# A change to a kernel

A Trainium2 kernel in raw Bass. Each change is traced through the code before it is run; then its result is given, and at the end why.

## The inputs

From the reference program:

~~~python
D_MODEL = 2048
BATCH = 1
SEQ = 256
DEPTH = 1
CONV_DIM = D_MODEL
CONV_WIDTH = 3
GDN_K_HEADS = 16
GDN_V_HEADS = 32
GDN_K_DIM = D_MODEL // GDN_K_HEADS
GDN_V_DIM = D_MODEL // GDN_V_HEADS
GDN_QK_WIDTH = GDN_K_HEADS * GDN_K_DIM
GDN_V_WIDTH = GDN_V_HEADS * GDN_V_DIM
GDN_CONV_WIDTH = 4
GDN_CHUNK = 64
FOX_HEADS = 16
FOX_DIM = D_MODEL // FOX_HEADS
FOX_WIDTH = FOX_HEADS * FOX_DIM
Q_BLOCK = 128
D_FF = 4 * D_MODEL
LN_EPS = 1e-5
NORM_EPS = 1e-6
DEEPNORM_ALPHA = (2 * DEPTH) ** 0.25
DEEPNORM_BETA = (8 * DEPTH) ** -0.25
SPLIT_SIZES = (CONV_DIM, CONV_DIM, CONV_DIM,
               GDN_QK_WIDTH, GDN_QK_WIDTH, GDN_V_WIDTH, GDN_V_WIDTH,
               GDN_V_HEADS, GDN_V_HEADS,
               FOX_WIDTH, FOX_WIDTH, FOX_WIDTH, FOX_HEADS,
               D_MODEL, D_MODEL, D_MODEL)
IN_WIDTH = sum(SPLIT_SIZES)
kernel_name = 'hybrid_conv_gdn_fox_gated_merge_deepnorm_adaln'
~~~

The reference program's inputs, by name, type and shape:

~~~text
x: float32 [1, 256, 2048]
c: float32 [1, 2048]
w_ada: float32 [1, 2048, 12288]
b_ada: float32 [1, 12288]
w_in: float32 [1, 2048, 26704]
conv_w: float32 [1, 3, 2048]
gdn_conv_w: float32 [1, 4, 6144]
gdn_a_log: float32 [1, 32]
gdn_dt_bias: float32 [1, 32]
gdn_norm_w: float32 [1, 64]
fox_f_bias: float32 [1, 16]
w_branch_a: float32 [1, 2048, 2048]
w_branch_b: float32 [1, 2048, 2048]
w_branch_c: float32 [1, 2048, 2048]
w_o: float32 [1, 2048, 2048]
ln1_g: float32 [1, 2048]
ln1_b: float32 [1, 2048]
w_ff1: float32 [1, 2048, 8192]
w_ff2: float32 [1, 8192, 2048]
ln2_g: float32 [1, 2048]
ln2_b: float32 [1, 2048]
~~~

## The kernel

This version passes the check below. Parts that the changes do not touch are left out, as marked.

~~~python
import concourse.bass as bass
from concourse import mybir
from contextlib import ExitStack
import math
F32 = mybir.dt.float32
F32R = mybir.dt.float32r
ALU = mybir.AluOpType
ACT = mybir.ActivationFunctionType
P = 128
S = 256
MT = S // P
D = 2048
KT = D // P
NC = 512
NCH = D // NC
BPC = NC // P
UK = 2
UPJ = KT // UK
RAWS = 4
PARTS = 4
LEAD = 3
U2 = 4
DFF = 4 * D
# ... lines 24 to 32 left out
TAPS_A, TAPS_G = 3, 4
LN_EPS, NORM_EPS = 1e-5, 1e-6
LOG_TERMS = 8
ALPHA = 2.0 ** 0.25
BIG = 1e30
NMOD = 6 * NCH
NMOD_FIRST = 2 * NCH
# ... lines 40 to 51 left out
MODS = 2
MMODS = NMOD - NMOD_FIRST - MODS * NCH
MAIN_RAW = MAIN_UNITS + MODS * UPJ
MOD_AFTER = (5, 7, 9, 11, 13, 15, 18, 21, 45, 47, 49, 51, 53, 55, 57, 60)
MERGES = 3 * NCH
MERGE_UNITS = MERGES * 2 * UPJ
# ... lines 58 to 60 left out
R_MERGE = R_MAIN + NCH * MAIN_RAW
R_OUT = R_MERGE + MERGE_UNITS + MMODS * UPJ
R_FF = R_OUT + NCH * UPJ
J_MERGE = NCH * len(MAIN_JOBS)
J_OUT = J_MERGE + 3 * NCH * 2
J_FF = J_OUT + NCH
FFQ = DFF // D
FF_JOBS = 2 * NCH
# ... lines 69 to 71 left out
AT_W, AT_D = (86, 91), (88, 93)
AT_Y, AT_Z, AT_X, AT_O = (95, 102), (96, 103), (98, 105), (99, 106)
AT_KS, AT_FK = 100, 108
# ... lines 75 to 80 stand in the diff
        g, half = divmod(n, 2)
        for m in range(UPJ):
            if half == 0 and g and m == UPJ // 2:
# ... lines 84 to 103 left out
def plain_place(u):
# ... lines 105 to 107 left out
        self.sem, self.per, self.made = sem, per, 0
    def value(self, i, k):
        return i * self.per + k
class Order:
    def __init__(self, eng, sem):
        self.eng, self.sem, self.base, self.i, self.pad, self.n, self.last = eng, sem, 0, 0, 0, 0, None
    def begin(self, i, pad):
        self.i, self.pad, self.n, self.last = i, pad, 0, None
    def do(self, ins, sig=None, k=None):
        if sig is None:
            self.n += 1
            ins.then_inc(self.sem, 1)
            self.last = (self.sem, self.i * self.pad + (self.base + self.n))
        else:
            sig.made += 1
            ins.then_inc(sig.sem, 1)
            self.last = (sig.sem, sig.value(self.i, k))
    def do_count(self, ins, sem, value):
        ins.then_inc(sem, 1)
        self.last = (sem, value)
    def after(self):
        if self.last is not None:
            self.eng.wait_ge(self.last[0], self.last[1])
            self.last = None
    def end(self, passes=1):
        assert self.n <= self.pad, (self.n, self.pad)
        self.after()
        if self.n:
            self.eng.wait_ge(self.sem, self.i * self.pad + (self.base + self.n))
        if self.pad > self.n:
            self.eng.sem_inc(self.sem, self.pad - self.n)
        self.base += passes * self.pad
        self.i = 0
def layer_program(nc, x, c, w_ada, b_ada, w_in, conv_w, gdn_conv_w, gdn_a_log, gdn_dt_bias,
# ... lines 142 to 144 left out
    with ctx:
# ... lines 146 to 157 left out
        w_hi = sb("w_hi", [P, PARTS, UK, NC], F32R)
        w_lo = sb("w_lo", [P, PARTS, UK, NC], F32R)
        u_hi = sb("u_hi", [P, KT, S], F32R)
        u_lo = sb("u_lo", [P, KT, S], F32R)
# ... lines 162 to 169 left out
        FQ = sb("FQ", [P, BPC, S])
        FK = sb("FK", [P, BPC, S])
# ... lines 172 to 174 left out
        TT = sb("TT", [P, KPC, QH, P])
# ... lines 176 to 184 left out
        VB = [VC[:, h, :].rearrange("p (t r c) -> p t r c", t=MT, r=2) for h in range(KPC)]
# ... lines 186 to 214 left out
        cur_cwa = sb("cur_cwa", [P, TAPS_A, BPC])
        eps_b = sb("eps_b", [P, 3])
# ... lines 217 to 239 left out
        z_hi = sb("z_hi", [P, KT, S], F32R, at=tmp_at)
        z_lo = sb("z_lo", [P, KT, S], F32R, at=tmp_at + 16384)
        merged = sb("merged", [P, MT, D], at=tmp_at + 32768)
        sig = sb("sig", [P, MT, NC], at=tmp_at + 49152)
        gated = sb("gated", [P, MT, NC], at=tmp_at + 53248)
        x1 = sb("x1", [P, MT, D], at=y_at)
        xr = sb("xr", [P, MT, D], at=y_at + 16384)
        gate_b = sb("gate_b", [P, D], at=y_at + 32768)
        u2_ring = sb("u2_ring", [P, U2, NC], at=y_at + 32768)
        ln_g = sb("ln_g", [P, D], at=y_at + 40960)
        ln_b = sb("ln_b", [P, D], at=tmp_at + 49152)
        gate2_b = sb("gate2_b", [P, D], at=tmp_at + 32768)
        ff_part = sb("ff_part", [P, MT, NC], at=tmp_at + 32768 + 8192)
        stats = sb("stats", [P, MT, NCH, 6], at=tmp_at + 57344)
        aggr = sb("aggr", [P, MT, 2], at=tmp_at + 57344 + 256)
        rstd = sb("rstd", [P, MT], at=tmp_at + 57344 + 288)
# ... lines 256 to 259 left out
        acc = [ctx.enter_context(nc.psum_tensor(f"acc{p}", [P, MT, NC], F32)) for p in range(2)]
        bank = [ctx.enter_context(nc.psum_tensor(f"bank{p}", [P, NC], F32)) for p in range(4)]
# ... lines 262 to 264 left out
        raw_free, hi_ready, lo_ready, units_used = (
            signal(n) for n in ("raw_free", "hi_ready", "lo_ready", "units_used"))
        acc_free = [signal(f"acc_free{p}") for p in range(2)]
        own = {n: ctx.enter_context(nc.semaphore(f"{n}_order")) for n in ("act", "dve", "pool")}
        met = {n: signal(f"{n}_met") for n in ("pe", "act", "dve", "pool")}
        c_in, x_in, p_in, g_in, ws_in, ln_in, stored, slots_granted, beta_out, beta_in, decay_out = (
            signal(n) for n in ("c_in", "x_in", "p_in", "g_in", "ws_in", "ln_in", "stored", "slots_granted",
# ... lines 272 to 275 left out
        N = {}
        for name, per in dict(
# ... lines 278 to 284 stand in the diff
                d_made=4, decay_made=4, kk_done=4, low_made=4, it_masked=4, tt_zero=1, yn_zero=1,
                inv_made=1, t_turned=2 * len(LEVELS), w_done=4 * len(LEVELS), w_made=4 * len(LEVELS),
                d_done=4 * len(LEVELS), tt_made=4 * len(LEVELS), vb_made=4,
                y_done=4 * MT, yn_made=4 * MT, z_done=4 * MT, r_made=4 * MT, x_done=4 * MT, vn_made=4 * MT,
                vs_made=4, s_made=4, ks_done=4, r1_made=4, qs_made=4, in_done=4 * MT, o0_made=4, o1_made=4,
# ... lines 290 to 296 stand in the diff
                macc_full=1, mcol_full=1, mod_full=1).items():
            N[name] = signal(name, per)
# ... lines 299 to 303 left out
        w_ff1_t = w_ff1[0].rearrange("(k p) n -> p k n", p=P)
# ... lines 305 to 323 left out
        def job_wait(eng, j):
            eng.wait_ge(units_used.sem, j * UPJ + (PARTS + UPJ))
        @block.sync
        def _(sp):
            def load(r, rl, src, k0, col):
                if not isinstance(col, int):
                    col = sp.snap(col)
                if not isinstance(k0, int):
                    k0 = sp.snap(k0)
                sp.wait_ge(raw_free.sem, r + 1)
                if isinstance(r, int) and RAWS <= r < len(FIRST) + RAWS:
                    kind, n, m = FIRST[r - RAWS]
                    if kind == "m":
                        sp.wait_ge(N["raw_summed"].sem, n * UPJ + m + 1)
                sp.sem_inc(slots_granted.sem, 1)
                sp.dma_start(raw[:, rl % RAWS, :, :], src[:, bass.ds(k0, UK), bass.ds(col, NC)]
                             ).then_inc(raw_ready[rl % RAWS].sem, 16)
# ... lines 341 to 379 left out
            with sp.Fori(0, NCH // 2) as i:
                for u in range(2 * UPJ):
                    load(i * (2 * UPJ) + (R_OUT + u), u, w_o_t, UK * (u % UPJ), i * (2 * NC) + u // UPJ * NC)
            with sp.Fori(0, FFQ) as q:
                for j in range(FF_JOBS):
                    for u in range(UPJ):
                        r = q * (FF_JOBS * UPJ) + (R_FF + j * UPJ + u)
                        if j < NCH:
# ... lines 388 to 395 stand in the diff
            sp.wait_ge(stored.sem, 16 * MT)
        @block.gpsimd
        def _(pool):
            o = Order(pool, own["pool"])
            g = nc.gpsimd
            o.begin(0, 60)
            o.do(g.memset(ident[:, :], 0.0))
# ... lines 403 to 463 left out
        def _(act):
            o = Order(act, own["act"])
            a = nc.scalar
            def activate(dst, src, func, name=None, k=None, **kw):
                o.do(a.activation(dst, src, func, **kw), N[name] if name else None, k)
            def hi_unit(n, u, r, rl):
                act.wait_ge(raw_ready[rl % RAWS].sem, r)
                act.wait_ge(units_used.sem, n + 1)
                a.activation(w_hi[:, u % PARTS, :, :], raw[:, rl % RAWS, :, :], ACT.Copy).then_inc(hi_ready.sem, 1)
            def slots(i, units, unit0, raws, raw0, place, count):
                def one():
                    s = count[0]
                    count[0] += 1
                    if s % 2 and s // 2 < units:
                        u = s // 2 + LEAD
                        rl = place(u)
                        hi_unit(i * units + (unit0 + u), u, i * (16 * raws // RAWS) + 16 * ((raw0 + rl) // RAWS + 1), rl)
                def go_on(times=1):
                    for _ in range(times):
                        one()
                return go_on
# ... lines 485 to 495 left out
            act.dma_start(rows[0:TAPS_A * KT, 3, :], conv_w[0].rearrange("w (r p) -> (w r) p", p=P)).then_inc(p_in.sem, 16)
            for at, n, src in ((0, VH, gdn_a_log), (VH, VH, gdn_dt_bias), (2 * VH, FH, fox_f_bias)):
                act.dma_start(gpar[:, at:at + n], src[0].partition_broadcast(P)).then_inc(g_in.sem, 16)
            act.dma_start(norm_w[:, :], gdn_norm_w[0].partition_broadcast(P)).then_inc(g_in.sem, 16)
# ... lines 500 to 524 left out
            for group in range(FIRST_GROUPS):
                act.wait_ge(N["mod_first"].sem, group + 1)
                for g in (2 * group, 2 * group + 1):
                    k = 2 * g
                    activate(uT[:, k, :], uT[:, k, :], ACT.Identity, "u_even", g + 1,
                             scale=mod[:, KT + k:KT + k + 1], bias=mod[:, k:k + 1])
# ... lines 531 to 541 left out
            for i in range(NCH):
# ... lines 543 to 550 left out
                def take_job(i, job, dst, func=ACT.Copy):
                    job_wait(act, i * len(MAIN_JOBS) + job)
                    o.do_count(a.activation(dst, acc[job % 2][:, :, :], func),
                               acc_free[job % 2].sem, i * (len(MAIN_JOBS) // 2) + (job // 2 + 2))
                def take_last(i):
                    act.wait_ge(N["c_turned"].sem, N["c_turned"].value(i, 2))
# ... lines 557 to 566 left out
                def load_decay():
                    for t in range(MT):
                        src = decay_d[t, i * VPC:(i + 1) * VPC, :].rearrange("(h r) c -> h (r c)", r=2)
                        act.dma_start(IT[:, :, 2 * t:2 * t + 2, :].rearrange("p h r c -> p h (r c)"),
                                      src.partition_broadcast(P)).then_inc(decay_in.sem, 16)
# ... lines 572 to 574 left out
                if i:
                    to(1)
                    take_last(i - 1)
                    act.wait_ge(N["c_turned"].sem, N["c_turned"].value(i - 1, 3))
# ... lines 579 to 594 left out
                if i == 0:
# ... lines 596 to 599 left out
                    act.wait_ge(N["beta_turned"].sem, 1)
                    activate(beta_T[0:VH, :, :], bank[0][0:VH, 0:MT * P].rearrange("p (m c) -> p m c", m=MT), ACT.Copy, scale=-1.0)
                    act.wait_ge(N["sums_done"].sem, 1)
# ... lines 603 to 611 left out
                    act.wait_ge(N["decay_left"].sem, 1)
# ... lines 613 to 729 left out
                for f in range(KPC):
                    for t in range(MT):
                        s_ = SC[:, f, t * P:(1 + 2 * t) * P]
                        activate(s_, s_, ACT.Copy, *(("prob_made", 1) if (f, t) == (KPC - 1, MT - 1) else ()),
                                 scale=fmax[:, 1, MT * f + t:MT * f + t + 1])
# ... lines 735 to 742 left out
                wait("c_turned", 1)
# ... lines 744 to 749 left out
                o.end(NCH if i == NCH - 1 else 0)
            o.begin(0, 4)
            take_last(NCH - 1)
            o.end()
            meet(act, "act", 1, o)
# ... lines 755 to 760 stand in the diff
                o.begin(0, 10)
                if b:
                    job_wait(act, J_MERGE + 2 * NCH * b - 1)
                hi_split(z_hi, yT[b], "y_hi", 4 * b + 1)
                o.end()
                o.begin(0, 10)
                for i in range(NCH):
                    g = b * NCH + i
                    while count[0] < g * 4 * UPJ + KT + 1:
                        next_slot()
                    j = J_MERGE + 2 * g
# ... lines 772 to 813 stand in the diff
                next_slot = slots(i, FF_JOBS * UPJ, J_FF * UPJ, FF_JOBS * UPJ, R_FF, plain_place, count)
                if i == 0:
                    for g in range(KT // 2):
# ... lines 817 to 819 left out
                            act.wait_ge(N["u2_lo"].sem, g - U2 + 1)
                        activate(u2(g, 0), bank[k % 4][:, 0:S], ACT.Identity, "u2_even", g + 1,
# ... lines 822 to 827 stand in the diff
                    o.end()
                    o.begin(0, 60)
                for j in range(NCH):
                    while count[0] < (j + 1) * KT:
                        next_slot()
                    job_wait(act, i * FF_JOBS + (J_FF + j))
                    if j:
                        act.wait_ge(N["h_turned"].sem, N["h_turned"].value(i, j))
                    o.do_count(a.activation(stage[:, :, :], acc[j % 2][:, :, :], ACT.Relu),
                               acc_free[j % 2].sem, i * (FF_JOBS // 2) + ((J_FF + j) // 2 + 2))
# ... lines 838 to 840 left out
                    act.wait_ge(N["h_turned"].sem, N["h_turned"].value(i, j + 1))
                    for h in range(2):
# ... lines 843 to 856 stand in the diff
            o = Order(dve, own["dve"])
            v = nc.vector
            def tt(dst, in0, in1, op, name=None, k=None):
                o.do(v.tensor_tensor(dst, in0, in1, op), N[name] if name else None, k)
            def ts(dst, in0, s1, s2, op0, op1=ALU.bypass, name=None, k=None):
                o.do(v.tensor_scalar(dst, in0, s1, s2, op0, op1), N[name] if name else None, k)
            def stt(dst, in0, scalar, in1, op0, op1, name=None, k=None):
                o.do(v.scalar_tensor_tensor(dst, in0, scalar, in1, op0, op1), N[name] if name else None, k)
            def copy(dst, src, name=None, k=None):
                o.do(v.tensor_copy(dst, src), N[name] if name else None, k)
            def lo_unit(n, u, rl):
                dve.wait_ge(hi_ready.sem, n + 1)
                dve.wait_ge(units_used.sem, n + 1)
                v.tensor_tensor(w_lo[:, u % PARTS, :, :], raw[:, rl % RAWS, :, :], w_hi[:, u % PARTS, :, :],
                                ALU.subtract).then_inc(lo_ready.sem, 1)
                dve.wait_ge(lo_ready.sem, n + 1)
# ... lines 873 to 885 left out
            def slots(i, units, unit0, raws, raw0, place, count):
                def one():
                    s = count[0]
                    count[0] += 1
                    if s % 2 and s // 2 < units:
                        u = s // 2 + LEAD
                        rl = place(u)
                        lo_unit(i * units + (unit0 + u), u, rl)
                        m = mod_after(u) if place is raw_place and u < MAIN_UNITS else None
                        if place is merge_place:
                            m = merge_mod_after(u)
                            if m is not None:
                                n = m // UPJ
                                if m % UPJ == 0 and n >= 2:
                                    dve.wait_ge(N["mcol_full"].sem, n - 1)
                                rl += 1
                                mod_unit(m % UPJ, 16 * ((raw0 + rl) // RAWS + 1), rl, macc[:, n % 2, :])
                                if m % UPJ == UPJ - 1:
                                    dve.sem_inc(N["macc_full"].sem, 1)
                        elif m is not None:
                            n = m // UPJ
                            if m % UPJ == 0 and (i or n >= 2):
                                dve.wait_ge(N["mcol_done"].sem, N["mcol_done"].value(i, n - 1))
                            rl += 1
                            mod_unit(m % UPJ, i * (16 * raws // RAWS) + 16 * ((raw0 + rl) // RAWS + 1), rl, macc[:, n % 2, :])
                            if m % UPJ == UPJ - 1:
                                dve.sem_inc(N["macc_ready"].sem, 1)
                def go_on(times=1):
                    for _ in range(times):
                        one()
                return go_on
# ... lines 917 to 964 left out
            for i in range(NCH):
# ... lines 966 to 997 left out
                def small_sums():
                    dve.wait_ge(N["sums_in"].sem, 1)
# ... lines 1000 to 1013 left out
                def taps(dst, srcs, w, ntap, sig_name, sig_k, between=0, first=0):
                    for n in range(first, ntap):
                        o.after()
                        for b in range(BPC):
                            tap = ntap - 1 - n
                            last = n == ntap - 1 and b == BPC - 1
                            args = (sig_name, sig_k) if last else (None, None)
                            if n == 0:
                                ts(dst[:, b, :], srcs(b), w(b, tap), None, ALU.mult, name=args[0], k=args[1])
                            else:
                                stt(dst[:, b, n:S], srcs(b)[:, 0:S - n], w(b, tap), dst[:, b, n:S], ALU.mult, ALU.add, *args)
                        next_slot(between)
# ... lines 1026 to 1031 left out
                def make_ya(i, count):
                    dve.wait_ge(N["c_turned"].sem, N["c_turned"].value(i, 3))
# ... lines 1034 to 1051 left out
                def take_heads():
                    dve.wait_ge(N["heads_made"].sem, 1)
# ... lines 1054 to 1130 left out
                for n, l in enumerate(LEVELS):
# ... lines 1132 to 1139 left out
                    for h in range(KPC):
                        wait("d_done", 4 * n + h + 1)
                        dst = second_halves(TT[:, h, :, :], l)
# ... lines 1143 to 1147 left out
                for t in range(MT):
                    to(AT_Z[t] + 1)
                    for h in range(KPC):
                        wait("z_done", 4 * t + h + 1)
                        for r in range(2):
                            dst = VB[h][low_rows, t, r, :]
                            stt(dst, bank[h][low_rows, r_cols(3 * P, r)], cur[low_rows, 2, t, 2 * h + r:2 * h + r + 1], dst,
                                ALU.mult, ALU.add, *(("r_made", 4 * t + h + 1) if r else ()))
                    if t == 0:
# ... lines 1157 to 1162 left out
                        for h in range(KPC):
                            wait("ks_done", h + 1)
                            for r in range(2):
                                dst = VB[h][:, 1, r, :]
# ... lines 1167 to 1211 left out
                for h in range(2):
                    for q in range(2):
                        copy(yT[2][:, bass.ds(i * BPC + 2 * h + q, 1), :].rearrange("p a b -> p (a b)"), bank[2 * h + q][:, 0:S],
                             *(("yc_made", 1) if (h, q) == (1, 1) else ()))
                to(AT_CH + 1)
                wait("cc_made", 1)
                wait("c_turned", 2)
                o.after()
# ... lines 1220 to 1226 stand in the diff
            make_ya(NCH - 1, NCH)
            o.end()
            meet(dve, "dve", 1, o)
            o.begin(0, 160)
            count = [0]
            next_slot = slots(0, MERGE_UNITS, J_MERGE * UPJ, 0, R_MERGE, merge_place, count)
            def merge_to(slot):
                while count[0] < slot:
                    next_slot()
                    n, at = divmod(count[0] - 6, MERGE_COLUMNS)
                    if at == 0 and 0 < n <= MMODS or count[0] == MERGE_UNITS * UK:
                        n = n - 1 if at == 0 else MMODS - 1
# ... lines 1239 to 1250 stand in the diff
                    dve.wait_ge(acc_free[0].sem, j // 2 + 2)
                    mg = merged[:, :, i * NC:(i + 1) * NC]
                    if b:
                        o.do_count(v.tensor_tensor(gated[:, :, :], sig[:, :, :], acc[1][:, :, :], ALU.mult), acc_free[1].sem, j // 2 + 2)
                        o.after()
                        o.do_count(v.tensor_tensor(mg, mg, gated[:, :, :], ALU.add), N["merged_made"].sem, g + 1)
                    else:
                        o.do_count(v.tensor_tensor(mg, sig[:, :, :], acc[1][:, :, :], ALU.mult), acc_free[1].sem, j // 2 + 2)
# ... lines 1259 to 1268 stand in the diff
            ts(scale2, scale2, 1.0, None, ALU.add)
            o.after()
            tt(lnc[:, :, :], lnc[:, :, :], scale2.unsqueeze(1).broadcast_to([P, 2, KT]), ALU.mult)
            o.after()
            tt(lnc[:, 1, :], lnc[:, 1, :], mod[:, 3 * KT:4 * KT], ALU.add)
            o.after()
            ts(ln_g[:, :], ln_g[:, :], ALPHA, None, ALU.mult)
# ... lines 1276 to 1309 stand in the diff
            for i in range(FFQ):
                if i:
                    o.begin(i, 20)
                count = [0]
                next_slot = slots(i, FF_JOBS * UPJ, J_FF * UPJ, FF_JOBS * UPJ, R_FF, plain_place, count)
                if i == 0:
                    for g in range(KT // 2):
                        k = 2 * g + 1
                        dve.wait_ge(N["xhat_turned"].sem, k + 1)
                        if g >= U2:
                            dve.wait_ge(N["u2_lo"].sem, g - U2 + 1)
# ... lines 1321 to 1326 stand in the diff
                    o.after()
                    for n in range(2 * NCH):
                        next_slot(2)
                        cols = slice(n // 2 * NC, (n // 2 + 1) * NC)
                        if n % 2 == 0:
                            tt(xr[:, :, cols], x1[:, :, cols], ln_g[:, cols].unsqueeze(1).broadcast_to([P, MT, NC]), ALU.mult)
# ... lines 1333 to 1338 left out
                for j in range(NCH):
                    while count[0] < (j + 1) * KT:
# ... lines 1341 to 1343 left out
                    dve.wait_ge(N["h_hi"].sem, N["h_hi"].value(i, j + 1))
                    for h in range(2):
# ... lines 1346 to 1351 stand in the diff
                    cols = slice((j - NCH) * NC, (j - NCH + 1) * NC)
                    gb = gate2_b[:, cols].unsqueeze(1).broadcast_to([P, MT, NC])
                    o.after()
                    o.do_count(v.tensor_tensor(ff_part[:, :, :], acc[j % 2][:, :, :], gb, ALU.mult), acc_free[j % 2].sem,
                               i * (FF_JOBS // 2) + ((J_FF + j) // 2 + 2))
                    o.after()
                    tt(xr[:, :, cols], xr[:, :, cols], ff_part[:, :, :], ALU.add)
# ... lines 1359 to 1369 stand in the diff
            o.after()
        @block.tensor
        def _(pe):
            t_ = nc.tensor
            def mm(dst, lhsT, rhs, start=True, stop=True):
                return t_.matmul(dst, lhsT, rhs, start=start, stop=stop)
            def turn(dst, src):
                return t_.transpose(dst, src, ident[:, :])
            def k_tile(n, u, q, dst, j, left):
                k = UK * (u % UPJ) + q
                hi, lo = left
                if q == 0:
                    pe.wait_ge(lo_ready.sem, n + 1)
                if k == 0:
                    pe.wait_ge(acc_free[dst].sem, j)
                sl = u % PARTS
                for m in range(MT):
                    ms = slice(m * P, (m + 1) * P)
                    mm(acc[dst][:, m, :], hi[:, k, ms], w_hi[:, sl, q, :], k == 0, False)
                    mm(acc[dst][:, m, :], hi[:, k, ms], w_lo[:, sl, q, :], False, False)
# ... lines 1390 to 1395 stand in the diff
                    count[0] += 1
                    if s < 2 * units:
                        job = s // KT
                        k_tile(i * units + (unit0 + s // 2), s // 2, s % 2, job % 2,
                               i * (units // UPJ // 2) + (unit0 // UPJ + job) // 2 + 1, left(job, s))
                def go_on(times=1):
                    for _ in range(times):
                        one()
                return go_on
            pe.sem_inc(units_used.sem, PARTS)
            pe.sem_inc(acc_free[0].sem, 1)
            pe.sem_inc(acc_free[1].sem, 1)
# ... lines 1408 to 1425 left out
            def first_unit(n, m):
# ... lines 1427 to 1431 left out
                mm(acc[1][0:1, n % 2, :], c_act[:, k:k + 1], raw[:, r % RAWS, 1, :], m == 0, m == UPJ - 1).then_inc(N["raw_summed"].sem, 1)
# ... lines 1433 to 1475 left out
            def small_sums():
                pe.wait_ge(N["logs_made"].sem, 1)
                pe.wait_ge(N["beta_made"].sem, 1)
                for m in range(MT):
                    last = turn(bank[0][0:VH, m * P:(m + 1) * P], heads[:, 2, m, :])
                last.then_inc(N["beta_turned"].sem, 1)
# ... lines 1482 to 1488 left out
                mm(bank[1][:, at + FH:at + 2 * FH], upper[:, :], sm2[:, 1, 2 * VH:NSM], False, True).then_inc(N["sums_done"].sem, 1)
            for i in range(NCH):
# ... lines 1491 to 1494 left out
                def wait_taken(i, job):
                    pe.wait_ge(acc_free[job % 2].sem, i * (len(MAIN_JOBS) // 2) + (job // 2 + 2))
# ... lines 1497 to 1519 left out
                if i:
                    pe.wait_ge(N["ya_made"].sem, i)
# ... lines 1522 to 1524 left out
                if i:
                    pe.wait_ge(N["ch_made"].sem, i)
# ... lines 1527 to 1628 left out
                for h in range(KPC):
                    wait("s_made", h + 1)
                    wait("o0_made", h + 1)
                    mm(bank[h][:, 3 * P:4 * P], KC[:, h, P:2 * P], ST[h]).then_inc(N["ks_done"].sem, 1)
# ... lines 1633 to 1688 left out
            def merge_left(job, s):
                if job % 2 == 0:
                    return u_hi, u_lo
# ... lines 1692 to 1699 stand in the diff
                    pe.wait_ge(N["mod_full"].sem, n - 3)
                for b in range(BPC):
# ... lines 1702 to 1717 stand in the diff
                        pe.wait_ge(N["gate_made"].sem, NCH)
                    for b in range(BPC):
# ... lines 1720 to 1732 stand in the diff
                pe.wait_ge(N["xhat_made"].sem, k // BPC + 1)
                if k >= 4:
                    pe.wait_ge(N["u2_odd" if k % 2 else "u2_even"].sem, k // 2 - 1)
                for m in range(MT):
                    last = turn(bank[k % 4][:, m * P:(m + 1) * P], x1[:, m, k * P:(k + 1) * P])
# ... lines 1738 to 1740 left out
            for i in range(FFQ):
                count = [0]
                def ff_left(job, s):
                    if i == 0 and job == 0 and s % 2 == 0:
                        pe.wait_ge(N["u2_lo"].sem, s // 2 + 1)
                    if job < NCH:
                        return u_hi, u_lo
                    if job == NCH and s % 2 == 0:
                        pe.wait_ge(N["h_lo"].sem, N["h_lo"].value(i, (s - NCH * KT) // 2 + 1))
                    return z_hi, z_lo
                next_slot = slots(i, FF_JOBS * UPJ, J_FF * UPJ, count, ff_left)
                if i == 0:
                    for k in range(6, KT):
# ... lines 1754 to 1759 stand in the diff
                        next_slot(2)
                        pe.wait_ge(N["squared"].sem, N["squared"].value(i, j + 1))
                        for b in range(BPC):
                            for m in range(MT):
                                last = turn(bank[2 * (j % 2) + b // 2][:, (b % 2) * S + m * P:(b % 2) * S + (m + 1) * P],
# ... lines 1765 to 1781 left out
~~~

## The check

Each version is built for the chip and then run in the instruction-level simulator with its race detector on. The run must end, and the outputs must be finite and agree with the reference within bounds. A version can fail by a data race, a semaphore race, a deadlock, NaN or inf, wrong values, a read of memory that it has not written, or a refusal by the build. The simulator fills memory that was never written with NaN and refuses most reads of bytes that still belong to an earlier tile.

## Change 1, to the kernel above

~~~diff
--- before.py
+++ after.py
@@ -75,6 +75,7 @@
 AT_SCORES, AT_YB, AT_PROB, AT_YC, AT_CC, AT_CH = 114, 122, 132, 136, 139, 146
 SLOTS = 2 * MAIN_UNITS
 BETA_UNIT = 24
+AT_HALF = NCH * KT - PARTS * UK
 AT_SMALL, AT_SUMS = KT + 1, 36
 def first_units():
     for n in range(NMOD_FIRST):
@@ -278,7 +279,7 @@
                 ident_made=1, masks_made=1, c_turned_in=1, c_made=1, x_turned=1, x_copied=1, rows_turned=1, rows_in=1,
                 macc_first=1, mcol_first=1, mod_first=1, raw_summed=1, row_in=1, u_even=1, u_odd=1,
                 u_hi_made=1, u_lo_made=1, small_done=1, small_in=1, small_neg=1, small_exp=1, small_sp=1, logs_made=1,
-                beta_made=1, beta_turned=1, sums_done=1, sums_in=1, decay_left=1, heads_made=1, ln_var=1, ln_rstd=1, out_made=1,
+                beta_made=1, beta_turned=1, sums_done=1, sums_in=1, decay_left=1, heads_made=1, ln_var=1, ln_root=1, half_done=1, out_made=1,
                 macc_ready=MODS, mcol_done=MODS, mod_made=MODS,
                 turned=3, taps_in=1, tap_made=3, conv_made=3, silu_made=3, sq_made=1, ssq_done=1, rn_made=1, qk_made=1,
                 tok_done=2, k_tok_in=1, v_tok_in=1,
@@ -290,7 +291,7 @@
                 osq_made=MT, rms_in=1, rms_out=1, rms_used=1, yb_tok=MT, yb_turned=1, yb_made=1,
                 f_turned=2, f_made=2, cum_done=1, bias_made=1, scores_done=1, fmax_made=1,
                 scored=1, fexp_made=1, finv_made=1, prob_made=1, prob_turned=1, probT_made=1, yc_done=1, yc_made=1,
-                c_turned=3, cc_made=1, ch_made=1, conv3_made=1, ya_made=1,
+                c_turned=3, cc_made=1, ch_made=1, ya_made=1,
                 y_hi=1, y_lo=1, z_turned=1, z_hi_made=1, z_lo_made=1, gate_done=1, gate_made=1,
                 merged_made=1, xhat_made=1, xhat_turned=1, u2_even=1, u2_odd=1, u2_hi=1, u2_lo=1,
                 base_made=1, squared=NCH, h_turned=NCH, h_hi=NCH, h_lo=UPJ,
@@ -388,8 +389,6 @@
                             load(r, u, w_ff1_t, UK * u, q * D + j * NC)
                         else:
                             load(r, u, w_ff2_t, q * KT + UK * u, (j - NCH) * NC)
-            for u in range(LEAD):
-                load(R_FF + FFQ * FF_JOBS * UPJ + u, u, w_ff1_t, UK * u, 0)
             for m in range(MT):
                 sp.wait_ge(N["out_made"].sem, m + 1)
                 sp.dma_start(out[0, m * P:(m + 1) * P, :], x1[:, m, :]).then_inc(stored.sem, 16)
@@ -755,6 +754,9 @@
             def hi_split(dst, src, name, first):
                 for n in range(4):
                     activate(dst[:, 4 * n:4 * n + 4, :], src[:, 4 * n:4 * n + 4, :], ACT.Copy, name, first + n)
+            def take_merged(n):
+                act.wait_ge(N["z_turned"].sem, n + 1)
+                activate(u_hi[:, 2 * n:2 * n + 2, :], bank[n % 4][:, :].rearrange("p (a b) -> p a b", a=2), ACT.Copy, "z_hi_made", n + 1)
             count = [0]
             next_slot = slots(0, MERGE_UNITS, J_MERGE * UPJ, 0, R_MERGE, merge_place, count)
             for b in range(3):
@@ -772,42 +774,53 @@
                     job_wait(act, j)
                     act.wait_ge(acc_free[1].sem, j // 2 + 1)
                     o.do_count(a.activation(sig[:, :, :], acc[0][:, :, :], ACT.Sigmoid), acc_free[0].sem, j // 2 + 2)
+                    if g == MERGES - 1:
+                        for n in range(6):
+                            while count[0] < g * 4 * UPJ + KT + 2 * n + 3:
+                                next_slot()
+                            take_merged(n)
                     while count[0] < (g + 1) * 4 * UPJ:
                         next_slot()
                 o.end()
             act.wait_ge(N["y_lo"].sem, 3 * 4)
             act.dma_start(x1[:, :, :], x[0].rearrange("(m p) n -> p m n", p=P)).then_inc(ln_in.sem, 16)
             act.dma_start(ln_g[:, :], ln1_g[0].partition_broadcast(P)).then_inc(ln_in.sem, 16)
-            o.begin(0, 40)
-            for n in range(8):
-                act.wait_ge(N["z_turned"].sem, n + 1)
-                activate(z_hi[:, 2 * n:2 * n + 2, :], bank[n % 4][:, :].rearrange("p (a b) -> p a b", a=2), ACT.Copy, "z_hi_made", n + 1)
+            o.begin(0, 100)
+            out_count = [0]
+            out_slot = slots(0, NCH * UPJ, J_OUT * UPJ, 0, R_OUT, plain_place, out_count)
+            def out_to(slot):
+                while out_count[0] < slot:
+                    out_slot()
+            out_to(5)
+            for n in (6, 7):
+                take_merged(n)
             act.wait_ge(N["merged_made"].sem, 3 * NCH)
             act.dma_start(ln_b[:, :], ln1_b[0].partition_broadcast(P)).then_inc(ln_in.sem, 16)
-            def gate_rows(which, dst):
-                for n in range(NCH):
+            out_to(9)
+            def gate_rows(which, dst, first):
+                for n in (first, first + 1):
                     act.wait_ge(N["gate_done"].sem, which * NCH + n + 1)
                     activate(dst[:, n * NC:(n + 1) * NC], bank[n][:, :], ACT.Copy, "gate_made", which * NCH + n + 1)
-            gate_rows(0, gate_b)
-            o.end()
-            with act.Fori(0, NCH // 2) as i:
-                count = [0]
-                next_slot = slots(i, 2 * UPJ, J_OUT * UPJ, 2 * UPJ, R_OUT, plain_place, count)
-                while count[0] < 4 * UPJ:
-                    next_slot()
-            def ln_scale(which):
-                act.wait_ge(N["ln_var"].sem, (which + 1) * MT)
-                activate(rstd[:, :], aggr[:, :, 1], ACT.Ln, bias=eps_b[:, 2:3])
-                o.after()
-                activate(rstd[:, :], rstd[:, :], ACT.Exp, "ln_rstd", which + 1, scale=-0.5)
-            o.begin(0, 60)
-            gate_rows(1, gate2_b)
-            ln_scale(0)
+            gate_rows(0, gate_b, 0)
+            gate_rows(0, gate_b, 2)
+            out_to(AT_HALF + 2)
+            def root(which, m):
+                act.wait_ge(N["ln_var"].sem, which * MT + m + 1)
+                activate(rstd[:, m:m + 1], aggr[:, m, 1:2], ACT.Sqrt, "ln_root", which * MT + m + 1, bias=eps_b[:, 2:3])
+            root(0, 0)
+            gate_rows(1, gate2_b, 0)
+            root(0, 1)
+            gate_rows(1, gate2_b, 2)
+            out_to(AT_HALF + 4)
             def make_hi(g):
                 act.wait_ge(N["u2_even"].sem, g + 1)
                 act.wait_ge(N["u2_odd"].sem, g + 1)
                 activate(u_hi[:, 2 * g:2 * g + 2, :], u2(g, 2), ACT.Copy, "u2_hi", g + 1)
             for i in range(FFQ):
+                if i == 1:
+                    act.wait_ge(N["base_made"].sem, 1)
+                    act.dma_start(ln_g[:, :], ln2_g[0].partition_broadcast(P)).then_inc(ln_in.sem, 16)
+                    act.dma_start(ln_b[:, :], ln2_b[0].partition_broadcast(P)).then_inc(ln_in.sem, 16)
                 if i:
                     o.begin(i, 60)
                 count = [0]
@@ -822,6 +835,8 @@
                                  scale=lnc[:, 0, k:k + 1], bias=lnc[:, 1, k:k + 1])
                         if g:
                             make_hi(g - 1)
+                        if 0 < g <= 2:
+                            out_to(AT_HALF + 2 * g + 4)
                         if g >= 2:
                             next_slot(2)
                     make_hi(KT // 2 - 1)
@@ -843,14 +858,12 @@
                         activate(z_hi[:, 4 * j + 2 * h:4 * j + 2 * h + 2, :],
                                  bank[2 * (j % 2) + h][:, :].rearrange("p (a b) -> p a b", a=2), ACT.Copy,
                                  *(("h_hi", j + 1) if h else ()))
-                while count[0] < FF_JOBS * KT:
+                while count[0] < FF_JOBS * KT - (2 * LEAD if i == FFQ - 1 else 0):
                     next_slot()
                 o.end(FFQ if i == FFQ - 1 else 0)
-            act.wait_ge(N["base_made"].sem, 1)
-            act.dma_start(ln_g[:, :], ln2_g[0].partition_broadcast(P)).then_inc(ln_in.sem, 16)
-            act.dma_start(ln_b[:, :], ln2_b[0].partition_broadcast(P)).then_inc(ln_in.sem, 16)
-            o.begin(0, 20)
-            ln_scale(1)
+            o.begin(0, 8)
+            for m in range(MT):
+                root(1, m)
             o.end()
         @block.vector
         def _(dve):
@@ -1220,7 +1233,7 @@
                 for h in range(2):
                     c2 = FQ[:, 2 * h:2 * h + 2, :].rearrange("p a b -> p (a b)")
                     tt(c2, c2, bank[2 + h][:, :], ALU.mult, *(("ch_made", 1) if h else ()))
-                taps(FK, lambda b: FQ[:, b, :], lambda b, tap: cur_cwa[:, tap, b:b + 1], TAPS_A, "conv3_made", 1)
+                taps(FK, lambda b: FQ[:, b, :], lambda b, tap: cur_cwa[:, tap, b:b + 1], TAPS_A, None, None)
                 to(SLOTS)
                 o.end(NCH if i == NCH - 1 else 0)
             o.begin(0, 4)
@@ -1239,12 +1252,20 @@
                         k = (NMOD - MMODS + n) * BPC
                         dve.wait_ge(N["mcol_full"].sem, n + 1)
                         tt(mod[:, k:k + BPC], bank[n % 4][:, 0:BPC], bada[:, k:k + BPC], ALU.add, "mod_full", n + 1)
+            def lower_merged(n):
+                dve.wait_ge(N["z_hi_made"].sem, n + 1)
+                tt(u_lo[:, 2 * n:2 * n + 2, :].rearrange("p a b -> p (a b)"), bank[n % 4][:, :],
+                   u_hi[:, 2 * n:2 * n + 2, :].rearrange("p a b -> p (a b)"), ALU.subtract, "z_lo_made", n + 1)
             for b in range(3):
                 for n in range(4):
                     dve.wait_ge(N["y_hi"].sem, 4 * b + n + 1)
                     tt(z_lo[:, 4 * n:4 * n + 4, :], yT[b][:, 4 * n:4 * n + 4, :], z_hi[:, 4 * n:4 * n + 4, :], ALU.subtract, "y_lo", 4 * b + n + 1)
                 for i in range(NCH):
                     g = b * NCH + i
+                    if g == MERGES - 1:
+                        for n in range(6):
+                            merge_to(g * 4 * UPJ + KT + 2 * n + 4)
+                            lower_merged(n)
                     merge_to((g + 1) * 4 * UPJ)
                     j = J_MERGE + 2 * g
                     job_wait(dve, j + 1)
@@ -1259,10 +1280,15 @@
                         o.after()
                         dve.sem_inc(N["merged_made"].sem, 1)
             o.end()
-            for n in range(8):
-                dve.wait_ge(N["z_hi_made"].sem, n + 1)
-                tt(z_lo[:, 2 * n:2 * n + 2, :].rearrange("p a b -> p (a b)"), bank[n % 4][:, :],
-                   z_hi[:, 2 * n:2 * n + 2, :].rearrange("p a b -> p (a b)"), ALU.subtract, "z_lo_made", n + 1)
+            out_count = [0]
+            out_slot = slots(0, NCH * UPJ, J_OUT * UPJ, 0, R_OUT, plain_place, out_count)
+            def out_to(slot):
+                while out_count[0] < slot:
+                    out_slot()
+            out_to(5)
+            for n in (6, 7):
+                lower_merged(n)
+            out_to(9)
             dve.wait_ge(ln_in.sem, 16 * 3)
             o.begin(0, 8)
             scale2 = mod[:, 4 * KT:5 * KT]
@@ -1276,34 +1302,46 @@
             ts(ln_b[:, :], ln_b[:, :], ALPHA, None, ALU.mult)
             o.end()
             dve.wait_ge(N["gate_made"].sem, NCH)
-            with dve.Fori(0, NCH // 2) as i:
-                o.begin(i, 8)
-                count = [0]
-                next_slot = slots(i, 2 * UPJ, J_OUT * UPJ, 2 * UPJ, R_OUT, plain_place, count)
-                for j in range(2):
-                    while count[0] < (j + 1) * KT:
-                        next_slot()
-                    job_wait(dve, i * 2 + (J_OUT + j))
-                    cols = bass.ds(i * (2 * NC) + j * NC, NC)
-                    gb = gate_b[:, cols].unsqueeze(1).broadcast_to([P, MT, NC])
-                    o.do_count(v.tensor_tensor(xr[:, :, cols], acc[j][:, :, :], gb, ALU.mult), acc_free[j].sem, i + (J_OUT // 2 + 2))
-                    o.after()
-                    stt(xr[:, :, cols], x1[:, :, cols], ALPHA, xr[:, :, cols], ALU.mult, ALU.add)
-                    o.after()
-                    for m in range(MT):
-                        o.do(v.bn_stats(stats[:, m, bass.ds(i * 2 + j, 1), :].rearrange("p a b -> p (a b)"), xr[:, m, cols]))
-                    o.after()
-                o.end(NCH // 2)
-            o.begin(0, 60)
-            def ln_statistics(which):
+            o.begin(0, 200)
+            def normalise(which, m, cols):
+                o.do(v.bn_stats(stats[:, m, NCH - 1, :], xr[:, m, cols]))
+                o.after()
+                o.do(v.bn_aggr(aggr[:, m, :], stats[:, m, :, :].rearrange("p a b -> p (a b)")), N["ln_var"], which * MT + m + 1)
+                dve.wait_ge(N["ln_root"].sem, which * MT + m + 1)
+                o.do(v.reciprocal(rstd[:, m:m + 1], rstd[:, m:m + 1]))
+                o.after()
+            def xhat(m, n):
+                ts(x1[:, m, n * NC:(n + 1) * NC], xr[:, m, n * NC:(n + 1) * NC], aggr[:, m, 0:1], rstd[:, m:m + 1],
+                   ALU.subtract, ALU.mult, *(("xhat_made", n + 1) if m else ()))
+            for j in range(NCH - 1):
+                out_to((j + 1) * KT)
+                job_wait(dve, J_OUT + j)
+                cols = slice(j * NC, (j + 1) * NC)
+                gb = gate_b[:, cols].unsqueeze(1).broadcast_to([P, MT, NC])
+                o.do_count(v.tensor_tensor(xr[:, :, cols], acc[j % 2][:, :, :], gb, ALU.mult), acc_free[j % 2].sem, j // 2 + J_OUT // 2 + 2)
+                o.after()
+                stt(xr[:, :, cols], x1[:, :, cols], ALPHA, xr[:, :, cols], ALU.mult, ALU.add)
+                o.after()
                 for m in range(MT):
-                    o.do(v.bn_aggr(aggr[:, m, :], stats[:, m, :, :].rearrange("p a b -> p (a b)")), N["ln_var"], which * MT + m + 1)
-                dve.wait_ge(N["ln_rstd"].sem, which + 1)
-            ln_statistics(0)
-            for n in range(NCH):
-                for m in range(MT):
-                    ts(x1[:, m, n * NC:(n + 1) * NC], xr[:, m, n * NC:(n + 1) * NC], aggr[:, m, 0:1], rstd[:, m:m + 1],
-                       ALU.subtract, ALU.mult, *(("xhat_made", n + 1) if m else ()))
+                    o.do(v.bn_stats(stats[:, m, j, :], xr[:, m, cols]))
+                o.after()
+            out_to(AT_HALF + 2)
+            cols = slice((NCH - 1) * NC, NCH * NC)
+            for m in range(MT):
+                if m:
+                    job_wait(dve, J_OUT + NCH - 1)
+                    o.do_count(v.tensor_tensor(xr[:, m, cols], acc[1][:, m, :], gate_b[:, cols], ALU.mult), acc_free[1].sem,
+                               (NCH - 1) // 2 + J_OUT // 2 + 2)
+                else:
+                    dve.wait_ge(N["half_done"].sem, 1)
+                    tt(xr[:, m, cols], acc[1][:, m, :], gate_b[:, cols], ALU.mult)
+                o.after()
+                stt(xr[:, m, cols], x1[:, m, cols], ALPHA, xr[:, m, cols], ALU.mult, ALU.add)
+                o.after()
+                normalise(0, m, cols)
+                for n in range(2 if m else NCH):
+                    xhat(m, n)
+            out_to(AT_HALF + 4)
             def make_lo(g):
                 dve.wait_ge(N["u2_hi"].sem, g + 1)
                 tt(u_lo[:, 2 * g:2 * g + 2, :], u2(g, 2), u_hi[:, 2 * g:2 * g + 2, :], ALU.subtract, "u2_lo", g + 1)
@@ -1321,6 +1359,9 @@
                         ts(u2(g, 1), bank[k % 4][:, 0:S], lnc[:, 0, k:k + 1], lnc[:, 1, k:k + 1], ALU.mult, ALU.add, name="u2_odd", k=g + 1)
                         if g:
                             make_lo(g - 1)
+                        if 0 < g <= 2:
+                            xhat(1, g + 1)
+                            out_to(AT_HALF + 2 * g + 4)
                         if g >= 2:
                             next_slot(2)
                     make_lo(KT // 2 - 1)
@@ -1346,6 +1387,8 @@
                         tt(z_lo[:, 4 * j + 2 * h:4 * j + 2 * h + 2, :].rearrange("p a b -> p (a b)"), bank[2 * (j % 2) + h][:, :],
                            z_hi[:, 4 * j + 2 * h:4 * j + 2 * h + 2, :].rearrange("p a b -> p (a b)"), ALU.subtract, "h_lo", 2 * j + h + 1)
                 for j in range(NCH, FF_JOBS):
+                    if i == FFQ - 1 and j == FF_JOBS - 1:
+                        break
                     while count[0] < (j + 1) * KT:
                         next_slot()
                     job_wait(dve, i * FF_JOBS + (J_FF + j))
@@ -1359,11 +1402,23 @@
                     o.after()
                     for m in range(MT):
                         o.do(v.bn_stats(stats[:, m, j - NCH, :], xr[:, m, cols]))
+                if i == FFQ - 1:
+                    while count[0] < FF_JOBS * KT - 2 * LEAD:
+                        next_slot()
                 o.end(FFQ if i == FFQ - 1 else 0)
             o.begin(0, 60)
-            ln_statistics(1)
             dve.wait_ge(ln_in.sem, 16 * 5)
+            cols = slice((NCH - 1) * NC, NCH * NC)
             for m in range(MT):
+                if m:
+                    job_wait(dve, J_FF + FFQ * FF_JOBS - 1)
+                else:
+                    dve.wait_ge(N["half_done"].sem, 2)
+                tt(ff_part[:, m, :], acc[1][:, m, :], gate2_b[:, cols], ALU.mult)
+                o.after()
+                tt(xr[:, m, cols], xr[:, m, cols], ff_part[:, m, :], ALU.add)
+                o.after()
+                normalise(1, m, cols)
                 stt(xr[:, m, :], xr[:, m, :], aggr[:, m, 0:1], ln_g[:, :], ALU.subtract, ALU.mult)
                 o.after()
                 stt(x1[:, m, :], xr[:, m, :], rstd[:, m:m + 1], ln_b[:, :], ALU.mult, ALU.add, "out_made", m + 1)
@@ -1390,6 +1445,23 @@
                     last = mm(acc[dst][:, m, :], lo[:, k, ms], w_hi[:, sl, q, :], False, k == KT - 1)
                 if q == UK - 1:
                     last.then_inc(units_used.sem, 1)
+            def last_units(n, dst, left):
+                hi, lo = left
+                for m in range(MT):
+                    ms = slice(m * P, (m + 1) * P)
+                    for v in range(PARTS):
+                        if m == 0:
+                            pe.wait_ge(lo_ready.sem, n + v + 1)
+                        sl = (n + v) % PARTS
+                        for q in range(UK):
+                            k = KT + (v - PARTS) * UK + q
+                            mm(acc[dst][:, m, :], hi[:, k, ms], w_hi[:, sl, q, :], False, False)
+                            mm(acc[dst][:, m, :], hi[:, k, ms], w_lo[:, sl, q, :], False, False)
+                            last = mm(acc[dst][:, m, :], lo[:, k, ms], w_hi[:, sl, q, :], False, k == KT - 1)
+                        if m == MT - 1:
+                            last.then_inc(units_used.sem, 1)
+                    if m == 0:
+                        last.then_inc(N["half_done"].sem, 1)
             def slots(i, units, unit0, count, left):
                 def one():
                     s = count[0]
@@ -1692,8 +1764,23 @@
                 if s % 4 == 0:
                     pe.wait_ge(N["y_lo"].sem, 4 * (job // (2 * NCH)) + s % KT // 4 + 1)
                 return z_hi, z_lo
+            def turn_merged(n):
+                pe.wait_ge(N["merged_made"].sem, 2 * NCH + n // 2 + 1)
+                if n >= 4:
+                    pe.wait_ge(N["z_lo_made"].sem, n - 3)
+                for q in range(2):
+                    k = 2 * n + q
+                    for m in range(MT):
+                        last = turn(bank[n % 4][:, q * S + m * P:q * S + (m + 1) * P], merged[:, m, k * P:(k + 1) * P])
+                last.then_inc(N["z_turned"].sem, 1)
             next_slot = slots(0, MERGE_UNITS, J_MERGE * UPJ, count, merge_left)
             for n in range(MMODS):
+                if n == MMODS - 1:
+                    pe.wait_ge(N["mod_full"].sem, n)
+                    for t in range(6):
+                        next_slot((MERGES - 1) * 4 * UPJ + KT + 2 * t + 2 - count[0])
+                        turn_merged(t)
+                    pe.wait_ge(N["z_lo_made"].sem, 4)
                 next_slot(min((n + 1) * MERGE_COLUMNS + 4, MERGE_UNITS * UK - 2) - count[0])
                 pe.wait_ge(N["macc_full"].sem, n + 1)
                 if n >= 4:
@@ -1702,16 +1789,6 @@
                     last = mm(bank[n % 4][:, b:b + 1], macc[:, n % 2, b * P:(b + 1) * P], ones[:, 0:1])
                 last.then_inc(N["mcol_full"].sem, 1)
             next_slot(MERGE_UNITS * UK - count[0])
-            pe.wait_ge(N["mod_full"].sem, MMODS)
-            for n in range(8):
-                pe.wait_ge(N["merged_made"].sem, 2 * NCH + n // 2 + 1)
-                if n >= 4:
-                    pe.wait_ge(N["z_lo_made"].sem, n - 3)
-                for q in range(2):
-                    k = 2 * n + q
-                    for m in range(MT):
-                        last = turn(bank[n % 4][:, q * S + m * P:q * S + (m + 1) * P], merged[:, m, k * P:(k + 1) * P])
-                last.then_inc(N["z_turned"].sem, 1)
             def gate_rows(which, at):
                 for n in range(NCH):
                     if which:
@@ -1720,13 +1797,21 @@
                         k = at + n * BPC + b
                         last = mm(bank[n][:, b * P:(b + 1) * P], mod[:, k:k + 1].broadcast_to([P, P]), ident[:, :])
                     last.then_inc(N["gate_done"].sem, 1)
+            count = [0]
+            def out_left(job, s):
+                if job == 0 and s % 2 == 0:
+                    pe.wait_ge(N["z_lo_made"].sem, s // 2 + 1)
+                return u_hi, u_lo
+            next_slot = slots(0, NCH * UPJ, J_OUT * UPJ, count, out_left)
+            next_slot(4)
+            pe.wait_ge(N["mod_full"].sem, MMODS)
+            for n in (6, 7):
+                turn_merged(n)
+            next_slot(4)
             pe.wait_ge(N["z_lo_made"].sem, 8)
             gate_rows(0, 2 * KT)
-            with pe.Fori(0, NCH // 2) as i:
-                count = [0]
-                next_slot = slots(i, 2 * UPJ, J_OUT * UPJ, count, lambda job, s: (z_hi, z_lo))
-                for _ in range(4 * UPJ):
-                    next_slot()
+            next_slot(AT_HALF - count[0])
+            last_units((J_OUT + NCH) * UPJ - PARTS, 1, (u_hi, u_lo))
             gate_rows(1, 5 * KT)
             pe.wait_ge(N["gate_made"].sem, 2 * NCH)
             def turn_xhat(k):
@@ -1754,6 +1839,10 @@
                         next_slot()
                         turn_xhat(k)
                 for j in range(FF_JOBS):
+                    if i == FFQ - 1 and j == FF_JOBS - 1:
+                        next_slot(FF_JOBS * KT - PARTS * UK - count[0])
+                        last_units((J_FF + FFQ * FF_JOBS) * UPJ - PARTS, 1, (z_hi, z_lo))
+                        break
                     while count[0] < (j + 1) * KT:
                         next_slot()
                     if j < NCH:
~~~

### Trace

1. The diff in order.
 - `AT_HALF = 64 - 8 = 56` is new. `conv3_made` goes, `ln_rstd` becomes `ln_root`, and `half_done` is added.
 - Sync loses the `LEAD` trailing loads.
 - ACT: `take_merged` writes `u_hi` instead of `z_hi`, six times inside merge 11 and twice after it. The output job is unrolled with `out_to`. `root` uses Sqrt per m. The ln2 DMAs move to `i == 1`. The last slots are cut by 6.
 - DVE: `taps` loses its signal. `lower_merged` writes `u_lo`. The last output column is done per m, with `normalise` and `xhat`. The last FF job moves to the tail.
 - PE: `last_units`, `turn_merged` inside the merge, and output jobs that read `u_hi, u_lo`.

2. Names. The semaphore total is unchanged: two new names, two removed. The printed lines use none of the removed names; left-out lines cannot be checked. `taps(..., None, None)` makes the last operation count on the DVE's own semaphore, and `o.end` waits for that count, so FK is complete there. It adds one to `n`; the pad of that loop is left out.

3. Does `take_merged` overwrite `u_hi` while it is read? Even merge jobs read `u_hi, u_lo`, odd ones `z_hi, z_lo`. At g = 11 ACT first runs `job_wait(act, j)` for job 22, the last even one, which covers all its units. `lower_merged` waits on `z_hi_made`, so it follows through ACT. Job 23 reads only z.

4. Slots in merge 11 (start 352, half 368, end 384). PE stops at 370+2t, so units 0..184+t are used. ACT stops at 371+2n; its last odd slot 369+2n makes unit 187+n, needing unit 183+n used. DVE stops at 372+2n; slot 371+2n makes unit 188+n, needing unit 184+n used, which holds.
 For n = 0, DVE needs `hi_ready` of unit 188, which ACT makes after `take_merged(0)`. That waits only for `z_turned` 1, which PE gives at 370. For n = 5, unit 193 needs unit 189; PE has used 0..189 at 380. No cycle.

5. Are merged columns ready? Turns 0..5 wait for `merged_made` 9, 9, 10, 10, 11, 11, given by g = 8, 9, 10, all before DVE enters g = 11. Turns 6 and 7 need 12 and now come after the merge slots.

6. Banks against the mod columns. MMODS = 24-8-8 = 8. `MERGE_COLUMNS` is left out, yet DVE's `count[0] == MERGE_UNITS * UK` branch serves column 7. A value of 47 or less would also fire `at == 0` with n = 8 and serve column 7 twice, so 48 is the consistent value (384/8). With it PE enters n = 7 at slot 340 and waits `mod_full` 7, which DVE makes at count 342. Slot 341 needs unit 169 used, and 340 slots give it.
 Column 7 goes to bank 3, held by turn 3; `pe.wait_ge(N["z_lo_made"].sem, 4)` frees it. Turn 7 reuses bank 3 after `mod_full` 8. DVE meets column 7 at 384, whose slot 383 needs unit 190; PE's 382 slots give it. The bank order is closed.

7. Start of the output job. LEAD has made units 0..2. PE does slots 0..3 with `z_lo_made` 1 and 2, turns 6 and 7, then slots 4..7. `out_to(5)` makes units 3 and 4 (needing unit 0 used); `out_to(9)` reaches unit 6 (unit 2 used), after turn 7. DVE reaches `gate_made` 4 after that; PE's gate rows need only `z_lo_made` 8. `ln_in` 48 counts x, ln_g and ln_b, all issued by then.

8. Raw and acc values. With i = 0 and u up to 34 the raw value is `16*((R_OUT+u)//4+1)`, equal to the old 64*i form. `acc_free` is `j//2 + J_OUT//2 + 2`, the old `i + J_OUT//2 + 2` for i = j//2.

9. `last_units`. PE has done 56 slots, units 0..27. The four parts hold 28..31, k = 8..15. `out_to(58)` makes slot 57, unit 31, which needs unit 27 used. The next unit, 32, needs unit 28 used, signalled only for m = 1; both engines call `out_to(60)` later. ACT's `root(0, 0)` needs only `half_done` through DVE. `root(0, 1)` follows gate rows 4 and 5, which PE produces after `last_units` without needing DVE's m = 1.
 DVE reads `acc[1][:, 0, :]` while PE writes `acc[1][:, 1, :]`. Each is 512 fp32, one 2 KiB bank, and the Trainium skill's PSUM page says different banks do not collide. The increment sits on the last m = 0 matmul.

10. `normalise`. Stats 0..2 are closed by `o.after`; stat 3 is awaited, then `bn_aggr`, then `ln_root`, reciprocal, `o.after`. The skill warns that a DVE statistic used as the next operation's scalar can be stale without a wait; each such read here has one. Sqrt(var+eps) then VectorE reciprocal matches exp(-0.5 ln). rstd columns are disjoint per m.
 Does `xhat_made` cover m = 0's xhat? The m = 1 `stt` is counted after them and `o.after` waits for the total, so yes.

11. The deferred `xhat(1, 2)` and `xhat(1, 3)`. PE turns k = 8 after `xhat_made` 3, made at DVE g = 1, which needs `xhat_turned` 4. PE k = 12 needs DVE g = 2, which needs turn k = 5, whose own need is `u2_odd` 1 from g = 0. FF units 0, 1, 2 come from `out_to` 60, 62, 64; PE consumes them at k = 6, 8, 10. `next_slot(2)` at g = 2 gives unit 3 for k = 12. Slots 0 and 2 need `u2_lo` 1 and 2, from g = 1 and 2. No wait points backwards.
 `make_hi` overwrites `u_hi` only after xhat of m = 1, hence after the output matmuls. `u2_ring` shares `gate_b`'s bytes; it is written after `xhat_turned`, behind the last gate_b read.

12. ln2 DMAs at `i == 1` wait for `base_made`. The printed base loop reads `ln_g` in its even steps; its finishing lines are left out. Those bytes (y+40960, t+49152) hold no other buffer then: `u2_ring` ends at y+40960 and `ff_part` at t+45056. `ln_in` 80 is awaited before use.

13. End of the last FF. ACT and DVE stop at 122; slot 121 makes unit 63, the last loaded one, so the removed loads are not missed. PE does 8 tiles, then `last_units` with `z_hi`. DVE breaks before job 7, waits out its counts in `o.end`, then handles m by m with `half_done` 2 and the final `job_wait`. ACT's `root(1, m)` matches. `rstd` and `ln_g` reads follow their waits. Slots pass without a hang.

14. Weighing. The riskiest new access is the rewrite of `u_hi` and `u_lo` during the merge, closed by `job_wait(act, j)` for job 22 and `z_hi_made`; next is the half-read of `acc[1]`, closed by `half_done` and separate banks. Residual risk lies in left-out pads and lines. The forecast is a pass.

Verdict before the run: it passes the check (chance of passing: 83 in 100).

### Result

The version passed the check. It also gave the right result on a Trainium2 chip.

## Why change 1 passed

A near version deadlocked:

~~~text
DeadlockException: Deadlock detected!
simulate(): machine quiescent with 5 timeline(s) still parked — deadlock:
  Core 0: SP waits for DVE, DVE waits for ACT, ACT waits for SP.
  The program has branches, so an instruction said to be still to come may never run.
  Core 0: SP is stuck at I-2525 (EventSemaphore, just before kernel.py:340): raw_free (Sem104) is 741 and must be >= 742. DVE I-12430 (EventSemaphore, just before kernel.py:883) would add 1, but comes 2 instructions after I-12427, where DVE is stuck; 252 more instructions would add to it.
[cut]
~~~

From that version to this one:

~~~diff
--- before.py
+++ after.py
@@ -787,9 +787,9 @@
             act.dma_start(ln_g[:, :], ln1_g[0].partition_broadcast(P)).then_inc(ln_in.sem, 16)
             o.begin(0, 100)
-            count = [0]
-            next_slot = slots(0, NCH * UPJ, J_OUT * UPJ, 0, R_OUT, plain_place, count)
+            out_count = [0]
+            out_slot = slots(0, NCH * UPJ, J_OUT * UPJ, 0, R_OUT, plain_place, out_count)
             def out_to(slot):
-                while count[0] < slot:
-                    next_slot()
+                while out_count[0] < slot:
+                    out_slot()
             out_to(5)
             for n in (6, 7):
@@ -1281,9 +1281,9 @@
                         dve.sem_inc(N["merged_made"].sem, 1)
             o.end()
-            count = [0]
-            next_slot = slots(0, NCH * UPJ, J_OUT * UPJ, 0, R_OUT, plain_place, count)
+            out_count = [0]
+            out_slot = slots(0, NCH * UPJ, J_OUT * UPJ, 0, R_OUT, plain_place, out_count)
             def out_to(slot):
-                while count[0] < slot:
-                    next_slot()
+                while out_count[0] < slot:
+                    out_slot()
             out_to(5)
             for n in (6, 7):
~~~

`out_to` is defined once but also called inside the feed-forward loop, as `out_to(AT_HALF + 2 * g + 4)`: 62 at g = 1 and 64 at g = 2. By then that loop has run `count = [0]` and `next_slot = slots(i, FF_JOBS * UPJ, ...)`. Python looks up a closure's free names when it is called. What keeps the version right is `while out_count[0] < slot: out_slot()`, since those names are never rebound. Slots 61 and 63 of the output job therefore convert feed-forward units 1 and 2.

In the near version `out_to` used `count` and `next_slot`, so `out_to(62)` advanced the new feed-forward slots: slot 1 makes unit 3, slot 3 unit 4, and units 1 and 2 are never made. ACT and DVE made the same error.

The message shows the ring SP, DVE, ACT. The exact waits are likely these. DVE at unit 3 waits in `dve.wait_ge(hi_ready.sem, n + 1)`, whose count ACT reaches only after another unit. ACT at unit 5 waits for `raw_ready`. SP cannot load unit 5 until one more raw slot is freed, which fits `raw_free` at 741, needing 742.

The deciding rule is Python name lookup, from the code.

The trace in hindsight. The forecast was right. Step 11 came closest: "FF units 0, 1, 2 come from `out_to` 60, 62, 64" is true, but it was taken without testing which `count` those calls advance, so the main risk stayed unexamined. Steps 3, 4 and 9 did close the `u_hi` rewrite, the merge slots and the half-read of `acc[1]`. 

Step 6 inferred `MERGE_COLUMNS` as 48. Steps 2 and 12 rested partly on left-out lines: the pad and the end of the base loop. The pass settles these for the simulator, and the separate chip run gave the right result.

To carry over. When a helper closure defined before a loop is also called inside it, check that the loop does not rebind the counter and slot function it uses; otherwise it advances the wrong job's units.
